# A change to a kernel

A Trainium2 kernel in raw Bass. Each change is traced through the code before it is run; then its result is given, and at the end why.

## The inputs

From the reference program:

~~~python
D_MODEL = 1024
BATCH = 1
SEQ = 256
DEPTH = 2
N_MIXERS = 2
PLE_DIM = 256
FFN_HIDDEN = ((8 * D_MODEL // 3 + 255) // 256) * 256
DA_HEADS = 8
DA_HEAD_DIM = D_MODEL // (2 * DA_HEADS)
Q_BLOCK = 128
NA_HEADS = 16
NA_HEAD_DIM = D_MODEL // NA_HEADS
GRID_W = 64
NA_KR = 8
NA_KC = 16
NORM_EPS = 1e-6
SUBLN_EPS = 1e-5
DEPTH_2 = 1
N_META = 16
D_MIX = D_MODEL
HEAD_DIM = 64
D_ATTN = D_MIX // 2
N_ATTN_HEADS = D_ATTN // HEAD_DIM
D_CONV = D_MIX - D_ATTN
N_CONV_GROUPS = D_CONV // HEAD_DIM
CONV_WIDTH = 3
D_FF = 4 * D_MODEL
EPS = 1e-5
NEG_INF = -1e30
D_IN_PROJ = 3 * D_ATTN + N_ATTN_HEADS + 3 * D_CONV
_drawn_inputs = setup_inputs
def setup_inputs(seed=0):
    out = dict(first_inputs(seed))
    for name, value in second_inputs(seed + 1).items():
        if name != "x":
            out[name + "_2"] = value
    return out
def setup_inputs(seed=0):
    import zlib
    import numpy as np
    out = dict(_drawn_inputs(seed))
    spreads = {}
    factors = {'norm_ple': 4.416,
     'da_lambda_k1': 8.0,
     'da_lambda_q2': 8.0,
     'out_norm_g_2': 3.834,
     'norm_mlp_g_2': 3.586,
     'final_norm_g_2': 2.697}
    for name, (base, spread) in spreads.items():
        noise = np.random.default_rng([zlib.crc32(name.encode()), seed]).standard_normal(out[name].shape)
        drawn = base * np.exp(spread * noise) if base else spread * noise
        out[name] = __import__('jax').numpy.asarray(drawn.astype(out[name].dtype))
    for name, factor in factors.items():
        out[name] = (out[name] * factor).astype(out[name].dtype)
    return out
~~~

## The kernel

This version passes the check below. Parts that the changes do not touch are left out, as marked.

~~~python
import math
from contextlib import ExitStack
import concourse.bass as bass
from concourse import mybir
ALU = mybir.AluOpType
ACT = mybir.ActivationFunctionType
F32 = mybir.dt.float32
F32R = mybir.dt.float32r
I32 = mybir.dt.int32
AX_X = mybir.AxisListType.X
P = 128
D = 1024
S = 256
TB = S // P
# ... lines 15 to 20 stand in the diff
LAYERS = 2
FFN = 2816
# ... lines 23 to 27 left out
MASKED = -1e30
GRID = 64
# ... lines 30 to 35 stand in the diff
        self.place = {k: n + 1 for n, k in enumerate(keys)}
        assert len(self.place) == len(keys)
    def nth(self, *key):
        return self.place[key]
def two_blocks_kernel(nc, t, out):
    ctx = ExitStack()
    with ctx:
        def sb(name, shape, dt=F32):
            return ctx.enter_context(nc.sbuf_tensor(name, shape, dt))
# ... lines 45 to 47 left out
        def add_cols(w, n0, halves=(0, 1)):
            wv = w.rearrange("(k p) n -> p k n", p=P)
            for kh in halves:
                units.append([(0, 512, wv[:, 4 * kh:4 * kh + 4, n0:n0 + 512])])
# ... lines 52 to 58 left out
        first = {}
        ffn_shape = {}
        for l in range(LAYERS):
            wqkv = t["da_w_qkv"][0] if l == 0 else t["na_w_qkv"][0]
            wo = t["da_w_o"][0] if l == 0 else t["na_w_o"][0]
# ... lines 64 to 71 left out
            n_it = FFN // 256
# ... lines 73 to 87 left out
        for part in "qkvbcu":
            first["in", part] = len(units)
# ... lines 90 to 103 stand in the diff
                add_rows(t["w_ff2_2"][0], 4 * (j - 1) + 2)
        NU = len(units)
        raw = sb("raw", [P, RAW, UNIT])
        wh = sb("wh", [P, RING, UNIT], F32R)
# ... lines 108 to 115 stand in the diff
        k_reg = kb_reg[:, 0:2176]
        b_reg = kb_reg[:, 2176:2176 + 16 * NEAR]
        v_reg = sb("v_reg", [P, 2048])
        ah = sb("ah", [P, 1024], F32R)
        al = sb("al", [P, 1024], F32R)
        p_in = sb("p_in", [P, 512])
        prob = sb("prob", [P, 3, 512])
        pt = sb("pt", [P, 2, 512])
        ident = sb("ident", [P, P])
# ... lines 125 to 131 left out
        r_sq = sb("r_sq", [P, 6, 2])
# ... lines 133 to 145 left out
        bank = [ctx.enter_context(nc.psum_tensor(f"bank{i}", [P, 512], F32)) for i in range(8)]
        q_t = q_reg[:, :].rearrange("p (g s) -> p g s", g=8)
        k_t = k_reg[:, 0:2048].rearrange("p (g s) -> p g s", g=8)
        pp = k_reg[:, 0:2048].rearrange("p (b n) -> p b n", b=TB)
# ... lines 150 to 152 left out
        e_s = q_reg[:, 0:1024].rearrange("p (b n) -> p b n", b=TB)
        a_s = v_reg[:, 0:1024].rearrange("p (b n) -> p b n", b=TB)
# ... lines 155 to 186 left out
        wf_h = ah[:, :].rearrange("p (k m) -> p k m", k=KD)
        wf_l = al[:, :].rearrange("p (k m) -> p k m", k=KD)
# ... lines 189 to 195 stand in the diff
        TURNS = []
# ... lines 197 to 203 stand in the diff
        for n in NORMS:
            if n == "fin1":
# ... lines 206 to 213 stand in the diff
        ATT = [(l, i) for l in range(3) for i in range(16)]
        ITS = [(l, j, b) for l in range(3) for j in range(ffn_shape[l][0]) for b in range(2)]
# ... lines 216 to 218 left out
        s_used = sem("unit_used")
        sumsq = Order(sem("sumsq"), SQ)
        normed = Order(sem("normed"), NRM)
        rooted = Order(sem("rooted"), [(n,) for n in LATER if n != "mix1"])
        turned = Order(sem("turned"), TURNS)
        turned_hi = Order(sem("turned_hi"), TURNS)
        turned_lo = Order(sem("turned_lo"), TURNS)
# ... lines 226 to 228 left out
        diag_ready = Order(sem("diag_ready"), [("mix1",), ("mix2",)])
        r_spread = Order(sem("r_spread"), [("mix1",), ("mix2",)])
        r_ready = Order(sem("r_ready"), [("mix1",), ("mix2",)])
# ... lines 232 to 243 left out
        heads = Order(sem("heads"), [(0, c, b) for c in range(2) for b in range(2)] + [(2, 1), (2, 0)])
        emb_turned = Order(sem("emb_turned"), [(l,) for l in range(2)])
        emb_hi = Order(sem("emb_hi"), [(l,) for l in range(2)])
        emb_lo = Order(sem("emb_lo"), [(l,) for l in range(2)])
        pp_done = Order(sem("pp_done"), [(l,) for l in range(2)])
# ... lines 249 to 262 stand in the diff
        act_a = Order(sem("act_a"), ITS)
        a_turned = Order(sem("a_turned"), ITS)
        a_hi = Order(sem("a_hi"), ITS)
        a_lo = Order(sem("a_lo"), ITS)
# ... lines 267 to 301 left out
        def used(eng, u):
            eng.wait_ge(s_used, u + 1)
        def wait(eng, order, *key):
            eng.wait_ge(order.sem, order.nth(*key))
        def turn_bank(name, b, c):
            if (name, c) == ("att2", 1):
                return bank[2 + b]
# ... lines 309 to 314 stand in the diff
        @block.sync
        def _(sp):
            for b in range(TB):
                sp.dma_start(h[:, b, :], t["x"][0].rearrange("(b p) n -> p b n", p=P)[:, b, :]).then_inc(s_x[b], 16)
            for i in range(NU):
                if i >= RAW:
                    sp.wait_ge(s_lo, i - RAW + 1)
                dst = raw[:, i % RAW, :]
                dst = dst.rearrange("p (k n) -> p k n", n=1024 if units[i][0][1] == 1024 else 512)
                for c0, c1, src in units[i]:
                    sp.dma_start(dst[:, :, c0:c1], src).then_inc(s_raw[i % RAW], 16)
            for b in range(TB):
                wait(sp, normed, "fin2", b, 1)
# ... lines 328 to 335 left out
        def _(pool):
# ... lines 337 to 428 left out
        def _(act):
# ... lines 430 to 443 left out
            def square(name, b, c, junk, src=h):
                i = 4 * NORMS.index(name) + 2 * b + c
                nc.scalar.activation(junk, src[:, b, 512 * c:512 * c + 512], ACT.Square, scale=D ** -0.5,
                                     accum_out=stat[:, i:i + 1]).then_inc(sumsq.sem, 1)
            def squares_and_turns(stage, name, c):
                for b in range(TB):
                    i = 2 * c + b
                    wait(act, added, stage, c, b)
                    square(name, b, c, prob[:, i, :] if i < 3 else pt[:, 0, :])
                    turn_hi(name, b, c)
            def turn_hi(name, b, c):
                wait(act, turned, name, b, c)
                nc.scalar.activation(xh[:, 4 * c:4 * c + 4, tok(b)],
                                     turn_bank(name, b, c)[:, :].rearrange("p (k s) -> p k s", k=4),
                                     ACT.Copy).then_inc(turned_hi.sem, 1)
# ... lines 459 to 463 left out
            act.dma_start(meta_gain, t["norm_mix_g_2"][0].partition_broadcast(META)).then_inc(s_meta, 16)
# ... lines 465 to 473 left out
            act.wait_ge(s_meta, 32)
            nc.scalar.activation(meta_n, meta_s, ACT.Square, scale=D ** -0.5,
# ... lines 476 to 482 stand in the diff
            def attention_step(l, s):
                if s < 16:
# ... lines 485 to 513 left out
                if l == 0 and 0 <= e < 16 and e % 4 == 3:
                    g = e // 4
                    wait(act, valued, 0, e)
                    nc.scalar.activation(hn[:, :, 256 * g:256 * g + 256],
                                         bank[7][:, :].rearrange("p (b n) -> p b n", b=TB), ACT.Copy).then_inc(o_out0.sem, 1)
# ... lines 519 to 523 left out
                    for b in range(TB):
                        for m in range(2):
                            at, col = P * (2 * b + m), 4 * b + 2 * (g % 2) + m
# ... lines 527 to 529 left out
            def spread_root(name, src):
                wait(act, r_spread, name)
                nc.scalar.activation(r_cols[:, META:T], src[:, 0:S], ACT.Copy).then_inc(r_ready.sem, 1)
            def feed_forward(l):
                n_it, kt, dn = ffn_shape[l]
                name = f"ffn{l}"
# ... lines 536 to 543 stand in the diff
                            wait(act, rooted, name)
                        if b == 0:
                            wait(act, up_done, l, j)
# ... lines 547 to 556 stand in the diff
                        wait(act, a_turned, l, j, b)
                        nc.scalar.activation(ah[:, 0:256 * kt].rearrange("p (k s) -> p k s", s=S)[:, :, b * P:(b + 1) * P],
                                             bank[6 + b][:, 0:kt * P].rearrange("p (k s) -> p k s", s=P),
                                             ACT.Copy).then_inc(a_hi.sem, 1)
                split_to(first["down", l, n_it - 1] + dn + 3)
            for l in range(LAYERS):
# ... lines 563 to 583 left out
                nc.scalar.activation(ah[:, 512:1024], bank[6][:, :], ACT.Copy).then_inc(emb_hi.sem, 1)
# ... lines 585 to 603 left out
                def pp_out(b):
                    if b == 0:
                        if l == 0:
                            act.wait_ge(s_near, 16)
                        wait(act, pp_done, l)
# ... lines 609 to 619 stand in the diff
                for n in range(2):
# ... lines 621 to 624 left out
                    for b in range(TB):
                        if n == 0:
                            wait(act, rooted, name)
                        if b == 0:
                            wait(act, summed, f"gt{l}", n)
                        else:
                            used(act, u + 1)
# ... lines 632 to 638 stand in the diff
                        at = 512 * (2 * n + b)
                        square("mix1" if l == 0 else "fin1", b, n, q_reg[:, at:at + 512])
                    if l == 1:
                        for b in range(TB):
                            wait(act, normed, "fin1", b, n)
                            at = 2 * T + 512 * (2 * n + b)
# ... lines 645 to 652 left out
            nc.scalar.activation(f_e, f_e, ACT.Exp, scale=-1.0).then_inc(s_fe, 1)
# ... lines 654 to 691 left out
            for c in range(2):
                for b in range(TB):
                    wait(act, added, "dn2", c, b)
                    square("fin2", b, c, hn[:, b, 512 * c:512 * c + 512])
        @block.tensor
        def _(pe):
            def unit(u):
                pe.wait_ge(s_lo, u + 1)
                return wh[:, u % RING, :], wl[:, u % RING, :]
            def three(dst, lhs, rhs, start, stop):
                (lh, ll), (rh, rl) = lhs, rhs
                nc.tensor.matmul(dst, lh, rh, start=start, stop=False, skip_group_check=True)
                nc.tensor.matmul(dst, lh, rl, start=False, stop=False, skip_group_check=True)
                return nc.tensor.matmul(dst, ll, rh, start=False, stop=stop, skip_group_check=True)
            def x_of(k, cols):
                return xh[:, k, cols], xl[:, k, cols]
# ... lines 708 to 724 stand in the diff
                        need(name, b, kh)
# ... lines 726 to 737 stand in the diff
                for m in range(4):
                    cleared = shared and m % 2 == 1
                    for k in range(4):
                        ins = three(dst(m), (w_hi[:, k, m * P:(m + 1) * P], w_lo[:, k, m * P:(m + 1) * P]),
                                    x_of(4 * kh + k, cols), kh == 0 and k == 0 and not cleared,
# ... lines 743 to 750 stand in the diff
            def spread_root(name, dst):
                wait(pe, diag_ready, name)
                pe.wait_ge(s_ident, 3)
                nc.tensor.matmul(dst[:, 0:S], ones[:, :], diag, start=True, stop=True).then_inc(r_spread.sem, 1)
            def pair(first_bank):
                return lambda m: bank[first_bank + m // 2][:, 256 * (m % 2):256 * (m % 2) + 256]
            def attention_step(l, s):
                if s < 16:
# ... lines 759 to 769 left out
                    else:
# ... lines 771 to 774 left out
                        dst = bank[4 + s % 2]
                        nc.tensor.matmul(dst[:, 0:n], minus[:, g, :], f_c[:, 0:n], start=True, stop=False).then_inc(s_pe, 1)
# ... lines 777 to 802 left out
                if 0 <= i < 16:
# ... lines 804 to 809 left out
                    if l == 0:
                        dst = bank[7][:, 256 * b + P * (g % 2):256 * b + P * (g % 2) + P]
# ... lines 812 to 814 left out
                    elif l == 1:
                        for m in range(2):
                            hd = 2 * g + m
                            dst = bank[7][:, 256 * b + 64 * (hd % 4):256 * b + 64 * (hd % 4) + 64]
# ... lines 819 to 822 left out
                    else:
                        dst = bank[7][:, 256 * b + 64 * (g % 4):256 * b + 64 * (g % 4) + 64]
# ... lines 825 to 827 left out
                        ins = nc.tensor.matmul(dst, pt[0:META, b, 256:384], v_meta[:, 64 * g:64 * g + 64],
                                               start=False, stop=True)
                    ins.then_inc(valued.sem, 1)
# ... lines 831 to 873 stand in the diff
                    ins = nc.tensor.transpose(bank[6][:, META * k:META * k + META], meta_n[:, k * P:(k + 1) * P],
                                              ident[0:META, 0:META])
                ins.then_inc(turned.sem, 1)
            pe.wait_ge(s_ident, 1)
            for l in range(LAYERS):
# ... lines 879 to 885 stand in the diff
                        if i >= 2:
                            wait(pe, (q_ready, k_ready, v_ready)[(i - 2) % 3], l, (i - 2) // 3)
# ... lines 888 to 896 stand in the diff
                        if l == 0 and i == 0:
# ... lines 898 to 914 left out
                def wo_units(kh):
                    for n in range(2):
                        yield from tokens_unit(first["wo", l] + 2 * kh + n, kh, (bank[n], bank[2 + n]), f"att{l}", 0, 1,
                                               signal=summed.sem)
                def head_turns(c):
                    for b in range(TB):
                        if l == 0:
                            wait(pe, heads, 0, c, b)
# ... lines 923 to 934 left out
                run(tokens_unit(first["wo", l] + 2, 1, (bank[0], bank[2]), f"att{l}", 0, 1, signal=summed.sem))
                last = tokens_unit(first["wo", l] + 3, 1, (bank[1], bank[3]), f"att{l}", 0, 1, signal=summed.sem)
# ... lines 937 to 941 left out
                w_hi, w_lo = (w.rearrange("p (k n) -> p k n", k=2) for w in unit(first["pp", l]))
# ... lines 943 to 969 stand in the diff
                if kh == 0:
                    spread_root("mix2", bank[2])
            pe.wait_ge(s_wf, 2)
            for k in range(KD):
                ins = three(bank[3][:, 0:T], (wf_h[:, k, :], wf_l[:, k, :]), x_of(k, every), k == 0, k == KD - 1)
            ins.then_inc(s_fdone, 1)
# ... lines 976 to 982 stand in the diff
                for i, part in enumerate("bcu"):
# ... lines 984 to 999 left out
            for s in range(SLOTS - 2, 19):
                attention_step(2, s)
                if s == 14:
                    pe.wait_ge(s_y, 1)
                    for b in range(TB):
                        for m in range(4):
                            ins = nc.tensor.transpose(bank[b][:, m * P:(m + 1) * P], y_s[:, m, b * P:(b + 1) * P],
                                                      ident[:, :])
                    ins.then_inc(s_yturned, 1)
                if s == 17:
# ... lines 1010 to 1023 stand in the diff
            own = [0]
# ... lines 1025 to 1029 left out
            def split_to(n):
                while split[0] < min(n, NU):
                    i = split[0]
                    dve.wait_ge(s_hi, i + 1)
                    nc.vector.tensor_tensor(wl[:, i % RING, :], raw[:, i % RAW, :],
                                            wh[:, i % RING, :].bitcast(F32), ALU.subtract).then_inc(s_lo, 1)
# ... lines 1036 to 1048 left out
            def gain_there(i):
                if i == 0:
                    dve.wait_ge(s_gain_first, 16)
                else:
# ... lines 1053 to 1059 stand in the diff
                r_ = rstd[:, 2 * i:2 * i + 2]
                inv_root(r_, root_x[:, :])
                return r_
            def first_root(b, eps):
                wait(dve, sumsq, "mix0", b, 1)
# ... lines 1065 to 1068 left out
            def norm(name, b, r_):
# ... lines 1070 to 1072 left out
                for c in range(2):
                    cols = slice(512 * c, 512 * c + 512)
                    nc.vector.scalar_tensor_tensor(out=hn[:, b, cols], in0=h[:, b, cols],
                                                   scalar=r_, in1=gains[:, i % 2, cols], op0=ALU.mult,
# ... lines 1077 to 1083 stand in the diff
                                        ALU.mult).then_inc(normed.sem, 1)
            def late_roots(name, eps, factor):
                i = LATER.index(name)
# ... lines 1087 to 1094 left out
            def turn_lo(name, b, c):
                wait(dve, turned_hi, name, b, c)
                dst = (slice(None), slice(4 * c, 4 * c + 4), tok(b))
                nc.vector.tensor_tensor(xl[dst], turn_bank(name, b, c)[:, :].rearrange("p (k s) -> p k s", k=4),
                                        xh[dst].bitcast(F32), ALU.subtract).then_inc(turned_lo.sem, 1)
            def turns_lo(name, c):
# ... lines 1101 to 1107 stand in the diff
                                                bank[2 * b + n][:, :], ALU.add).then_inc(added.sem, 1)
# ... lines 1109 to 1116 stand in the diff
                        wait(dve, summed, stage, n)
                    else:
                        used(dve, units_of[n])
                return done
# ... lines 1121 to 1169 left out
            def head_norms(c):
                if c == 0:
                    dve.wait_ge(s_small, 16 * 7)
                for b in range(TB):
                    for m in range(4):
                        dst = hn[:, b, 512 * c + P * m:512 * c + P * (m + 1)]
                        at = 8 * c + 4 * b + m
                        ins = nc.vector.scalar_tensor_tensor(out=dst, in0=dst, scalar=hst[:, at:at + 1],
                                                             in1=sub_gain[:, :], op0=ALU.mult, op1=ALU.mult)
                    ins.then_inc(heads.sem, 1)
# ... lines 1180 to 1187 left out
            def second_head_norms(c, gain):
                for b in range(TB):
                    half = hn[:, b, 512 * c:512 * c + 512]
                    dst = half.rearrange("p (h d) -> p h d", h=8)
# ... lines 1192 to 1196 left out
                ins.then_inc(heads.sem, 1)
            def feed_forward(l):
                n_it, kt, dn = ffn_shape[l]
                name = f"ffn{l}"
                i_ = LATER.index(name)
# ... lines 1202 to 1223 stand in the diff
                        wait(dve, a_hi, l, j, b)
                        v = (slice(None), slice(None), slice(b * P, (b + 1) * P))
                        nc.vector.tensor_tensor(al[:, 0:256 * kt].rearrange("p (k s) -> p k s", s=S)[v],
                                                bank[6 + b][:, 0:kt * P].rearrange("p (k s) -> p k s", s=P),
                                                ah[:, 0:256 * kt].bitcast(F32).rearrange("p (k s) -> p k s", s=S)[v],
                                                ALU.subtract).then_inc(a_lo.sem, 1)
                u = first["down", l, n_it - 1] + dn
                split_to(u + 3)
                def done(n, b):
                    if (n, b) == (1, 1):
                        used(dve, u - 1)
                    else:
                        wait(dve, summed, f"dn{l}", n, b)
# ... lines 1237 to 1244 left out
            wait(dve, sumsq, "meta", 0, 0)
            dve.wait_ge(s_meta, 32)
            link(nc.vector.tensor_scalar(stat[0:META, 40:41], stat[0:META, 40:41], EPS_2, None, ALU.add))
            inv_root(rstd[0:META, 20:21], stat[0:META, 40:41])
            nc.vector.scalar_tensor_tensor(out=meta_n, in0=meta_s, scalar=rstd[0:META, 20:21], in1=meta_gain,
# ... lines 1250 to 1257 stand in the diff
                                                     scale=1.0, scalar=0.0, op0=ALU.mult, op1=ALU.add,
                                                     accum_out=lam[:, m:m + 1])
# ... lines 1260 to 1270 left out
            nc.vector.tensor_scalar(lam[:, 0:1], lam[:, 2:3], lam[:, 3:4], LAM_INIT, ALU.subtract, ALU.add).then_inc(s_lamr, 1)
# ... lines 1272 to 1441 left out
            for s in range(SLOTS - 2, 19):
# ... lines 1443 to 1469 left out
                if s == 17:
                    turns_lo("att2", 1)
            second_head_stats(0, head_s)
# ... lines 1473 to 1479 stand in the diff
                norm("fin2", b, r_[:, b:b + 1])
LAM_INIT = 0.8 - 0.6 * math.exp(-0.3 * 0)
LATER = ["ffn0", "ple0", "mix1", "ffn1", "ple1", "ffn2"]
# ... lines 1483 to 1497 left out
~~~

## The check

Each version is built for the chip and then run in the instruction-level simulator with its race detector on. The run must end, and the outputs must be finite and agree with the reference within bounds. A version can fail by a data race, a semaphore race, a deadlock, NaN or inf, wrong values, a read of memory that it has not written, or a refusal by the build. The simulator fills memory that was never written with NaN and refuses most reads of bytes that still belong to an earlier tile. The race detector takes semaphore waits and drains, with what follows from them, as order. Queue order serves between TensorE's matmuls and transposes, except in the row-tile case below; on another engine it does not order a compute instruction's write after an earlier compute instruction's read, whatever the distance. It also counts as data races, when nothing orders them, two engines on one PSUM bank and 32-partition quadrant, reads included; two matmuls from different row tiles of one tiling mode into one bank and quadrant; and two Pool instructions in which different Q7 cores both read or both write the same 16 partitions, the cores being counted from each operand's start partition. A wait on an engine's compute instruction covers its earlier compute instructions. Most reads of SBUF or PSUM bytes last written under another tensor's name are refused, padding included.

## Change 1, to the kernel above

~~~diff
--- before.py
+++ after.py
@@ -15,6 +15,8 @@
 META = 16
 T = META + S
 KD = D // P
+X0 = 64
+XP = X0 + S
 UNIT = 2048
 RAW = 4
 RING = 4
@@ -30,6 +32,8 @@
 KR, KC = 8, 16
 NEAR = 384
 RUN = 5 * 31 + 64
+def halves(name):
+    return (1, 0) if name in ("wo2", "ffn2") else (0, 1)
 class Order:
     def __init__(self, sem, keys):
         self.sem = sem
@@ -90,14 +94,14 @@
             add_cols(w_in, col_of[part])
         first["wo", 2] = len(units)
         for kh in (1, 0):
-            for n in range(2):
+            for n in halves("wo2"):
                 add_cols(t["w_out_2"][0], n * 512, (kh,))
         n_it = FF2 // 512
         ffn_shape[2] = (n_it, 4, 2)
         for j in range(n_it + 1):
             if j < n_it:
                 first["up", 2, j] = len(units)
-                add_cols(t["w_ff1_2"][0], j * 512)
+                add_cols(t["w_ff1_2"][0], j * 512, halves("ffn2") if j == 0 else (0, 1))
             if j >= 1:
                 first["down", 2, j - 1] = len(units)
                 add_rows(t["w_ff2_2"][0], 4 * (j - 1))
@@ -108,8 +112,8 @@
         wl = sb("wl", [P, RING, UNIT], F32R)
         h = sb("h", [P, TB, D])
         hn = sb("hn", [P, TB, D])
-        xh = sb("xh", [P, KD, T], F32R)
-        xl = sb("xl", [P, KD, T], F32R)
+        xh = sb("xh", [P, KD, XP], F32R)
+        xl = sb("xl", [P, KD, XP], F32R)
         gains = sb("gains", [P, 2, D])
         q_reg = sb("q_reg", [P, 2048])
         kb_reg = sb("kb_reg", [P, 2176 + 16 * NEAR])
@@ -189,7 +193,7 @@
         meta_s = k_reg[0:META, 0:D]
         meta_n = k_reg[0:META, D:2 * D]
         def tok(b):
-            return slice(META + b * P, META + (b + 1) * P)
+            return slice(X0 + b * P, X0 + (b + 1) * P)
         NORMS = ["mix0", "ffn0", "ple0", "mix1", "ffn1", "ple1", "fin1", "mix2", "ffn2", "fin2"]
         BC = [(b, c) for b in range(2) for c in range(2)]
         CB = [(b, c) for c in range(2) for b in range(2)]
@@ -197,7 +201,7 @@
         for l in range(3):
             TURNS += [(f"mix{l}", *k) for k in CB] + ([("meta", 0, 0)] if l == 0 else [])
             TURNS += [(f"att{l}", b, c) for c in ((0, 1) if l < 2 else (1, 0)) for b in range(2)]
-            TURNS += [(f"ffn{l}", *k) for k in CB]
+            TURNS += [(f"ffn{l}", b, c) for c in halves(f"ffn{l}") for b in range(2)]
             if l < 2:
                 TURNS += [(f"ple{l}", *k) for k in CB]
         SQ, NRM = [], []
@@ -206,8 +210,9 @@
                 SQ += [(m, b, c) for c in range(2) for m in ("fin1", "mix2") for b in range(2)]
                 NRM += [(m, b, c) for c in range(2) for b in range(2) for m in ("fin1", "mix2")]
             elif n != "mix2":
-                SQ += [(n, *k) for k in (BC if n == "mix0" else CB)]
-                NRM += [(n, *k) for k in (CB if n in LATER else BC)]
+                cb = [(b, c) for c in halves(n) for b in range(2)]
+                SQ += [(n, *k) for k in (BC if n == "mix0" else cb)]
+                NRM += [(n, *k) for k in (cb if n in LATER else BC)]
             if n == "mix0":
                 SQ.append(("meta", 0, 0))
                 NRM.append(("meta", 0, 0))
@@ -249,14 +254,15 @@
         pp_ready = Order(sem("pp_ready"), [(l, b) for l in range(2) for b in range(2)])
         SUMS = []
         for l in range(3):
-            SUMS += [(f"wo{l}", 0), (f"wo{l}", 1), (f"dn{l}", 0, 0), (f"dn{l}", 0, 1), (f"dn{l}", 1, 0)]
+            SUMS += [(f"wo{l}", n) for n in halves(f"wo{l}")]
+            SUMS += [(f"dn{l}", 0, 0), (f"dn{l}", 0, 1), (f"dn{l}", 1, 0)]
             SUMS += [(f"gt{l}", 0), (f"gt{l}", 1)] if l < 2 else []
         summed = Order(sem("summed"), SUMS)
         gate_e = Order(sem("gate_e"), [(l, n, b) for l in range(2) for n in range(2) for b in range(2)])
         RES = []
         for l in range(3):
             for stage in ("wo", "dn", "gt")[:3 if l < 2 else 2]:
-                RES += [(f"{stage}{l}", n, b) for n in range(2) for b in range(2)]
+                RES += [(f"{stage}{l}", n, b) for n in halves(f"{stage}{l}") for b in range(2)]
         added = Order(sem("added"), RES)
         up_done = Order(sem("up_done"), [(l, j) for l in range(3) for j in range(ffn_shape[l][0])])
         act_e = Order(sem("act_e"), ITS)
@@ -309,6 +315,10 @@
             if name in ("att0", "att1") and c == 0:
                 return bank[b]
             return bank[6 + b]
+        def up_bank(j, b):
+            return bank[2 * b] if j == 0 else bank[4 + b]
+        def pp_bank(b, n):
+            return bank[4 + n] if b == 0 else bank[2 * n]
         SLOTS = 12
         GROUP = (4, 4, 8)
         block = ctx.enter_context(nc.Block())
@@ -476,7 +486,7 @@
                                  accum_out=stat[0:META, 40:41]).then_inc(sumsq.sem, 1)
             split_to(4)
             wait(act, turned, "meta", 0, 0)
-            nc.scalar.activation(xh[:, :, 0:META], bank[6][:, 0:P].rearrange("p (k s) -> p k s", k=KD),
+            nc.scalar.activation(xh[:, :, X0 - META:X0], bank[6][:, 0:P].rearrange("p (k s) -> p k s", k=KD),
                                  ACT.Copy).then_inc(turned_hi.sem, 1)
             act.wait_ge(s_lamr, 1)
             nc.scalar.activation(lam[:, 2:4], lam[:, 0:2], ACT.Exp).then_inc(s_lamr, 1)
@@ -536,8 +546,8 @@
                 for j in range(n_it):
                     u = first["up", l, j]
                     if j == 0:
-                        squares_and_turns(f"wo{l}", name, 0)
-                        squares_and_turns(f"wo{l}", name, 1)
+                        for c in halves(name):
+                            squares_and_turns(f"wo{l}", name, c)
                     split_to(u + 2 + 3)
                     for b in range(TB):
                         if j == 0:
@@ -547,10 +557,10 @@
                         else:
                             used(act, u + 1)
                         if l < 2:
-                            ins = nc.scalar.activation(e_s[:, b, 0:256], bank[4 + b][:, 0:256], ACT.Tanh,
+                            ins = nc.scalar.activation(e_s[:, b, 0:256], up_bank(j, b)[:, 0:256], ACT.Tanh,
                                                        scale=r_half[:, LATER.index(name), b:b + 1])
                         else:
-                            ins = nc.scalar.activation(e_s[:, b, :], bank[4 + b][:, :], ACT.Relu)
+                            ins = nc.scalar.activation(e_s[:, b, :], up_bank(j, b)[:, :], ACT.Relu)
                         ins.then_inc(act_e.sem, 1)
                     split_to(u + 2 + (dn if j else 0) + 3)
                     for b in range(TB):
@@ -609,11 +619,11 @@
                     else:
                         used(act, first["pp", l])
                     for n in range(2):
-                        ins = nc.scalar.activation(pp[:, b, 512 * n:512 * n + 512], bank[4 + n][:, :], ACT.Copy, scale=0.5)
+                        ins = nc.scalar.activation(pp[:, b, 512 * n:512 * n + 512], pp_bank(b, n)[:, :], ACT.Copy, scale=0.5)
                     ins.then_inc(pp_ready.sem, 1)
-                pp_out(0)
                 wait(act, sumsq, f"ffn{l}", 1, 1)
                 squares_and_turns(f"dn{l}", name, 0)
+                pp_out(0)
                 pp_out(1)
                 squares_and_turns(f"dn{l}", name, 1)
                 split_to(first["gate", l] + 4)
@@ -632,7 +642,7 @@
                             wait(act, sumsq, name, 1, 1)
                         if n == 1:
                             wait(act, added, f"gt{l}", 0, b)
-                        nc.scalar.activation(prob[:, b, :], bank[2 * b if n == 0 else 4 + b][:, :], ACT.Tanh,
+                        nc.scalar.activation(prob[:, b, :], bank[2 * b + 1 if n == 0 else 4 + b][:, :], ACT.Tanh,
                                              scale=r_half[:, LATER.index(name), b:b + 1]).then_inc(gate_e.sem, 1)
                     for b in range(TB):
                         wait(act, added, f"gt{l}", n, b)
@@ -708,17 +718,19 @@
             def need(name, b, c):
                 wait(pe, turned_lo, name, b, c)
             def turn(name, b, c):
-                if c == 1 and not name.startswith("att"):
-                    need(name, b, 0)
+                if c == halves(name)[1] and not name.startswith("att"):
+                    need(name, b, 1 - c)
                 for k in range(4):
                     ins = nc.tensor.transpose(turn_bank(name, b, c)[:, k * P:(k + 1) * P],
                                               hn[:, b, (4 * c + k) * P:(4 * c + k + 1) * P], ident[:, :])
                 ins.then_inc(turned.sem, 1)
+            def norm_turn(name, b, c):
+                wait(pe, normed, name, b, c)
+                turn(name, b, c)
             def norm_turns(name, c):
                 for b in range(TB):
-                    wait(pe, normed, name, b, c)
-                    turn(name, b, c)
-            def tokens_unit(u, kh, banks, name, first_kh, last_kh, cols=(tok(0), tok(1)), signal=None):
+                    norm_turn(name, b, c)
+            def tokens_unit(u, kh, banks, name, first_kh, last_kh, cols=(tok(0), tok(1)), signal=None, fine=False):
                 w_hi, w_lo = (w.rearrange("p (k n) -> p k n", k=4) for w in unit(u))
                 for b, c in enumerate(cols):
                     if name and b < TB:
@@ -726,12 +738,14 @@
                     for k in range(4):
                         ins = three(banks[b][:, :], x_of(4 * kh + k, c), (w_hi[:, k, :], w_lo[:, k, :]),
                                     kh == first_kh and k == 0, kh == last_kh and k == 3)
+                        if fine and k < 3:
+                            yield
                     if b == len(cols) - 1:
                         ins.then_inc(s_used, 1)
                     elif b == 0 and kh == last_kh and signal:
                         ins.then_inc(signal, 1)
                     yield
-            def features_unit(u, kh, dst, shared, cols, name):
+            def features_unit(u, kh, dst, shared, cols, name, fine=False):
                 w_hi, w_lo = (w.rearrange("p (k n) -> p k n", k=4) for w in unit(u))
                 for b in range(TB):
                     need(name, b, kh)
@@ -743,8 +757,12 @@
                                     kh == 1 and k == 3)
                     if m == 3:
                         ins.then_inc(s_used, 1)
-                    if m % 2 == 1:
+                    if fine or m % 2 == 1:
                         yield
+            def first_unit(steps, name, spots):
+                for at, _ in enumerate(steps):
+                    if at in spots:
+                        norm_turn(name, spots.index(at), halves(name)[1])
             def run(steps):
                 for _ in steps:
                     pass
@@ -831,43 +849,52 @@
             def feed_forward(l):
                 n_it, kt, dn = ffn_shape[l]
                 name = f"ffn{l}"
-                for j in range(n_it + 1):
+                def a_turn(j, b):
+                    wait(pe, act_a, l, j, b)
+                    if j >= 1:
+                        wait(pe, a_lo, l, j - 1, b)
+                    for k in range(kt):
+                        ins = nc.tensor.transpose(bank[6 + b][:, k * P:(k + 1) * P],
+                                                  a_s[:, b, k * P:(k + 1) * P], ident[:, :])
+                    ins.then_inc(a_turned.sem, 1)
+                def up(j, at):
+                    banks = [up_bank(j, b) for b in range(TB)]
+                    order = halves(name) if j == 0 else (0, 1)
+                    return tokens_unit(first["up", l, j] + at, order[at], banks, name, *order, signal=up_done.sem,
+                                       fine=(j, at) == (0, 0))
+                for b in range(TB):
+                    wait(pe, added, f"wo{l}", halves(name)[0], b)
+                first_unit(up(0, 0), name, (1, 4))
+                run(up(0, 1))
+                for j in range(1, n_it + 1):
                     if j < n_it:
-                        if j >= 1:
+                        if j >= 2:
                             for b in range(TB):
                                 wait(pe, act_a, l, j - 1, b)
-                        u = first["up", l, j]
-                        run(tokens_unit(u, 0, (bank[4], bank[5]), name, 0, 1, signal=up_done.sem))
-                        if j == 0:
-                            norm_turns(name, 1)
-                        run(tokens_unit(u + 1, 1, (bank[4], bank[5]), name, 0, 1, signal=up_done.sem))
-                    if j >= 1:
-                        for d in range(dn):
-                            w_hi, w_lo = (w.rearrange("p (k n) -> p k n", k=2) for w in unit(first["down", l, j - 1] + d))
-                            last = j == n_it and d == dn - 1
-                            parts = [(b, k, n) for b in range(TB) for k in range(2) for n in range(2)]
-                            if last:
-                                parts = [(b, k, n) for n in range(2) for b in range(TB) for k in range(2)]
-                            for at, (b, k, n) in enumerate(parts):
-                                if d == 0:
-                                    wait(pe, a_lo, l, j - 1, b)
-                                cols = slice(S * (2 * d + k) + b * P, S * (2 * d + k) + (b + 1) * P)
-                                ins = three(bank[2 * b + n][:, :], (ah[:, cols], al[:, cols]),
-                                            (w_hi[:, k, 512 * n:512 * n + 512], w_lo[:, k, 512 * n:512 * n + 512]),
-                                            j == 1 and d == 0 and k == 0, last and k == 1)
-                                if at == 7:
-                                    ins.then_inc(s_used, 1)
-                                elif last and k == 1:
-                                    ins.then_inc(summed.sem, 1)
-                    if j < n_it:
-                        for b in range(TB):
-                            wait(pe, act_a, l, j, b)
-                            if j >= 1:
+                        run(up(j, 0))
+                        if j == 1:
+                            for b in range(TB):
+                                a_turn(0, b)
+                        run(up(j, 1))
+                    for d in range(dn):
+                        w_hi, w_lo = (w.rearrange("p (k n) -> p k n", k=2) for w in unit(first["down", l, j - 1] + d))
+                        last = j == n_it and d == dn - 1
+                        parts = [(b, k, n) for b in range(TB) for k in range(2) for n in range(2)]
+                        if last:
+                            parts = [(b, k, n) for n in range(2) for b in range(TB) for k in range(2)]
+                        for at, (b, k, n) in enumerate(parts):
+                            if d == 0:
                                 wait(pe, a_lo, l, j - 1, b)
-                            for k in range(kt):
-                                ins = nc.tensor.transpose(bank[6 + b][:, k * P:(k + 1) * P],
-                                                          a_s[:, b, k * P:(k + 1) * P], ident[:, :])
-                            ins.then_inc(a_turned.sem, 1)
+                            cols = slice(S * (2 * d + k) + b * P, S * (2 * d + k) + (b + 1) * P)
+                            ins = three(bank[2 * b + n][:, :], (ah[:, cols], al[:, cols]),
+                                        (w_hi[:, k, 512 * n:512 * n + 512], w_lo[:, k, 512 * n:512 * n + 512]),
+                                        j == 1 and d == 0 and k == 0, last and k == 1)
+                            if at == 7:
+                                ins.then_inc(s_used, 1)
+                            elif last and k == 1:
+                                ins.then_inc(summed.sem, 1)
+                            if j < n_it and d == dn - 1 and at % 4 == 3:
+                                a_turn(j, b)
             def meta_turn():
                 wait(pe, normed, "meta", 0, 0)
                 for k in range(KD):
@@ -879,7 +906,7 @@
                 mix = f"mix{l}"
                 if l == 0:
                     norm_turns(mix, 0)
-                x_cols = slice(META, T)
+                x_cols = slice(X0, XP)
                 def qkv_units(c):
                     for part in range(3):
                         i = 3 * c + part
@@ -888,9 +915,9 @@
                         u = first["qkv", l, c, part]
                         b0 = 2 * (i % 2)
                         for kh in range(2):
-                            if i == 0 and kh == 1:
-                                norm_turns(mix, 1)
-                            if part < 2:
+                            if i == 0 and kh == 0:
+                                first_unit(features_unit(u, 0, pair(b0), True, x_cols, mix, fine=True), mix, (1, 2))
+                            elif part < 2:
                                 yield from features_unit(u + kh, kh, pair(b0), True, x_cols, mix)
                             else:
                                 yield from tokens_unit(u + kh, kh, (bank[b0], bank[b0 + 1]), mix, 0, 1)
@@ -943,27 +970,27 @@
                 for b in range(TB):
                     if b == 1:
                         norm_turns(name, 0)
-                        wait(pe, pp_ready, l, 0)
                     for n in range(2):
                         for k in range(2):
                             cols = slice(512 + S * k + b * P, 512 + S * k + (b + 1) * P)
-                            ins = three(bank[4 + n][:, :], (ah[:, cols], al[:, cols]),
+                            ins = three(pp_bank(b, n)[:, :], (ah[:, cols], al[:, cols]),
                                         (w_hi[:, k, 512 * n:512 * n + 512], w_lo[:, k, 512 * n:512 * n + 512]),
                                         k == 0, k == 1)
                     ins.then_inc(pp_done.sem if b == 0 else s_used, 1)
                 norm_turns(name, 1)
                 for n in range(2):
+                    if n == 1:
+                        wait(pe, pp_ready, l, 0)
                     for kh in range(2):
                         steps = tokens_unit(first["gate", l] + 2 * n + kh, kh,
-                                            (bank[0], bank[2]) if n == 0 else (bank[4], bank[5]),
+                                            (bank[1], bank[3]) if n == 0 else (bank[4], bank[5]),
                                             name, 0, 1, signal=summed.sem)
                         if n == 1 and kh == 1:
                             next(steps)
                             norm_turns(f"mix{l + 1}", 0)
                         run(steps)
-            every, x_cols = slice(0, T), slice(META, T)
-            run(features_unit(first["in", "q"], 0, pair(0), True, x_cols, "mix2"))
-            norm_turns("mix2", 1)
+            every, x_cols = slice(X0 - META, XP), slice(X0, XP)
+            first_unit(features_unit(first["in", "q"], 0, pair(0), True, x_cols, "mix2", fine=True), "mix2", (1, 2))
             run(features_unit(first["in", "q"] + 1, 1, pair(0), True, x_cols, "mix2"))
             for kh in range(2):
                 run(features_unit(first["in", "k"] + kh, kh, lambda m: bank[4 + m][:, 0:T], False, every, "mix2"))
@@ -976,7 +1003,7 @@
             wait(pe, q_scaled, 2, 0)
             for kh in range(2):
                 run(tokens_unit(first["in", "v"] + kh, kh, (bank[0], bank[1], bank[2]), "mix2", 0, 1,
-                                (tok(0), tok(1), slice(0, P))))
+                                (tok(0), tok(1), slice(X0 - META, X0 - META + P))))
             wait(pe, k_ready, 2, 0)
             pe.wait_ge(s_consts2, 2)
             def bcu_units():
@@ -1010,14 +1037,18 @@
                     wait(pe, heads, 2, 1)
                     for b in range(TB):
                         turn("att2", b, 1)
-            for n in range(2):
-                run(tokens_unit(first["wo", 2] + n, 1, (bank[n], bank[n + 2]), "att2", 1, 0))
-            wait(pe, heads, 2, 0)
-            for b in range(TB):
-                turn("att2", b, 0)
-            for n in range(2):
-                run(tokens_unit(first["wo", 2] + 2 + n, 0, (bank[n], bank[n + 2]), "att2", 1, 0, signal=summed.sem))
-            norm_turns("ffn2", 0)
+            wo_banks = [(bank[n], bank[n + 2]) for n in halves("wo2")]
+            run(tokens_unit(first["wo", 2], 1, wo_banks[0], "att2", 1, 0))
+            for at, _ in enumerate(tokens_unit(first["wo", 2] + 1, 1, wo_banks[1], "att2", 1, 0, fine=True)):
+                if at == 4:
+                    wait(pe, heads, 2, 0)
+                    for b in range(TB):
+                        turn("att2", b, 0)
+            run(tokens_unit(first["wo", 2] + 2, 0, wo_banks[0], "att2", 1, 0, signal=summed.sem))
+            last = tokens_unit(first["wo", 2] + 3, 0, wo_banks[1], "att2", 1, 0, signal=summed.sem)
+            next(last)
+            norm_turns("ffn2", halves("ffn2")[0])
+            run(last)
             feed_forward(2)
         @block.vector
         def _(dve):
@@ -1053,7 +1084,7 @@
                     dve.wait_ge(s_gain[i % 2], 16 * ((i + 1) // 2))
             def row_roots(name, eps):
                 i = NORMS.index(name)
-                wait(dve, sumsq, name, 1, 1)
+                wait(dve, sumsq, name, 1, halves(name)[1])
                 parts = stat[:, 4 * i:4 * i + 4].rearrange("p (b c) -> p b c", b=TB)
                 link(nc.vector.scalar_tensor_tensor(out=root_x[:, :], in0=parts[:, :, 0], scalar=eps, in1=parts[:, :, 1],
                                                     op0=ALU.add, op1=ALU.add))
@@ -1077,7 +1108,7 @@
                                                    op1=ALU.mult).then_inc(normed.sem, 1)
             def scale_half(name, b, c, src=h, dst=hn):
                 i = NORMS.index(name)
-                if b == 0 and c == 0:
+                if b == 0 and c == halves(name)[0]:
                     gain_there(i)
                 cols = slice(512 * c, 512 * c + 512)
                 nc.vector.tensor_tensor(dst[:, b, cols], src[:, b, cols], gains[:, i % 2, cols],
@@ -1101,7 +1132,8 @@
                 for b in range(TB):
                     turn_lo(name, b, c)
             def add_scale(stage, name, done):
-                for n in range(2):
+                first_n, last_n = halves(stage)
+                for n in (first_n, last_n):
                     for b in range(TB):
                         done(n, b)
                         nc.vector.tensor_tensor(h[:, b, 512 * n:512 * n + 512], h[:, b, 512 * n:512 * n + 512],
@@ -1109,8 +1141,8 @@
                         if name:
                             wait(dve, added, stage, n, b)
                             scale_half(name, b, n)
-                        if stage in ("wo0", "wo1") and (n, b) == (1, 0):
-                            turns_lo(name, 0)
+                        if stage in ("wo0", "wo1", "wo2") and (n, b) == (last_n, 0):
+                            turns_lo(name, first_n)
             def done_half(stage, units_of):
                 def done(n, b):
                     if b == 0:
@@ -1202,22 +1234,20 @@
                 for j in range(n_it):
                     u = first["up", l, j]
                     if j == 0:
-                        if l == 2:
-                            turns_lo(name, 0)
-                        turns_lo(name, 1)
+                        turns_lo(name, halves(name)[1])
                         late_roots(name, EPS if l < 2 else EPS_2, 0.5 if l < 2 else 1.0)
                     split_to(u + 2 + (1 if j == 0 else 3))
                     for b in range(TB):
                         wait(dve, act_e, l, j, b)
                         if l < 2:
                             link(nc.vector.scalar_tensor_tensor(out=e_s[:, b, 256:512], in0=e_s[:, b, 0:256], scalar=1.0,
-                                                                in1=bank[4 + b][:, 0:256], op0=ALU.add, op1=ALU.mult))
+                                                                in1=up_bank(j, b)[:, 0:256], op0=ALU.add, op1=ALU.mult))
                             nc.vector.scalar_tensor_tensor(out=a_s[:, b, 0:256], in0=e_s[:, b, 256:512],
-                                                           scalar=r_sq[:, i_, b:b + 1], in1=bank[4 + b][:, 256:512],
+                                                           scalar=r_sq[:, i_, b:b + 1], in1=up_bank(j, b)[:, 256:512],
                                                            op0=ALU.mult, op1=ALU.mult).then_inc(act_a.sem, 1)
                         else:
                             nc.vector.scalar_tensor_tensor(out=a_s[:, b, :], in0=e_s[:, b, :],
-                                                           scalar=r_sq[:, i_, b:b + 1], in1=bank[4 + b][:, :],
+                                                           scalar=r_sq[:, i_, b:b + 1], in1=up_bank(j, b)[:, :],
                                                            op0=ALU.mult, op1=ALU.mult).then_inc(act_a.sem, 1)
                     split_to(u + 2 + (dn if j else 0) + 3)
                     for b in range(TB):
@@ -1250,8 +1280,8 @@
                                            op0=ALU.mult, op1=ALU.mult).then_inc(normed.sem, 1)
             split_to(4)
             wait(dve, turned_hi, "meta", 0, 0)
-            nc.vector.tensor_tensor(xl[:, :, 0:META], bank[6][:, 0:P].rearrange("p (k s) -> p k s", k=KD),
-                                    xh[:, :, 0:META].bitcast(F32), ALU.subtract).then_inc(turned_lo.sem, 1)
+            nc.vector.tensor_tensor(xl[:, :, X0 - META:X0], bank[6][:, 0:P].rearrange("p (k s) -> p k s", k=KD),
+                                    xh[:, :, X0 - META:X0].bitcast(F32), ALU.subtract).then_inc(turned_lo.sem, 1)
             dve.wait_ge(s_lamv, 64)
             for m in range(2):
                 ins = nc.vector.tensor_tensor_reduce(out=lam_out, in0=lams[:, 2 * m, :], in1=lams[:, 2 * m + 1, :],
@@ -1473,7 +1503,7 @@
             second_head_norms(0, head_g)
             turns_lo("att2", 0)
             split_to(first["wo", 2] + 2 + 4)
-            add_scale("wo2", "ffn2", done_half("wo2", [first["wo", 2] + 2, first["wo", 2] + 3]))
+            add_scale("wo2", "ffn2", done_half("wo2", [first["wo", 2] + 2 + halves("wo2").index(n) for n in range(2)]))
             feed_forward(2)
             r_ = row_roots("fin2", EPS_2)
             for b in range(TB):
~~~

### Trace

1. Hunks in order.
 - X0 = 64 and XP = 320 are added; xh and xl widen from 272 to 320 columns; tok(b) starts at 64. Meta columns move to 48..63 in the ACT copy, the DVE subtract, x_cols, every and the third v tile.
 - halves() gives (1, 0) for "wo2" and "ffn2". The unit list, TURNS, SQ, NRM, SUMS, RES, row_roots, scale_half, add_scale and done_half follow it.
 - up_bank puts the j = 0 up-projection in banks 0 and 2 instead of 4 and 5. pp_bank puts pp b = 1 in banks 0 and 2. Gate n = 0 moves to banks 1 and 3.
 - ACT: pp_out(0) moves after the first ple squares; the feed-forward evacuation reads up_bank.
 - PE: fine steps, norm_turn and first_unit; feed_forward is rewritten; the wait on pp_ready(l, 0) moves; the wo2 tail is reordered.
 - DVE: turns_lo("ffn2", ...) moves into add_scale.

2. Columns. Growth is 48 × 8 × 4 = 1536 B per partition per buffer, 3072 B in all; the total cannot be formed from the printed lines. Are unwritten columns read? `every` is slice(48, 320), 272 columns; meta writes 48..63 and tok writes 64..191 and 192..319. The v tile takes 48..175. Columns 0..47 have no printed reader. This closes.

3. Unit order for layer 2. With wo as the base W, the list becomes W: kh1 n1, W+1: kh1 n0, W+2: kh0 n1, W+3: kh0 n0. PE runs W and W+2 on banks (1, 3), W+1 and W+3 on banks (0, 2). done_half gives n = 0 the unit W+3 and n = 1 the unit W+2. SUMS holds ("wo2", 1) then ("wo2", 0), and PE signals in that order. The up j = 0 units are loaded kh 1 then kh 0, and up(0, at) takes order[at] = 1, 0. first_kh = 1 and last_kh = 0 set start and stop. All counts match.

4. sumsq and roots. ACT squares ffn2 c = 1 first, and SQ agrees. row_roots waits on (b 1, c 0), which is the fourth ffn2 increment. The body of late_roots is left out; the printed row_roots has the right wait for a caller.

5. The pp move, layers 0 and 1. PE writes pp b = 0 in banks 4 and 5, runs norm_turns(ple, 0), then pp b = 1 in banks 0 and 2. Those banks held dn n = 0. Are they free? norm_turns waits on normed(ple, b, 0) for b = 0 and 1, and DVE issues each scale_half after `wait(dve, added, stage, n, b)`, so both reads are over. Gate n = 0 in banks 1 and 3 follows norm_turns(ple, 1), which covers the dn n = 1 reads in the same way. Gate n = 1 in banks 4 and 5 follows `wait(pe, pp_ready, l, 0)`. ACT's pp_out(0) now follows turn_hi(ple, b, 0); PE's turns no longer wait on pp_ready, so there is no cycle. The DVE wait on pp_ready stands in left-out lines, so reuse of banks 0 and 2 by the next layer's qkv is not settled here.

6. mix first_unit. The fine features_unit yields at m = 0..3, and spots (1, 2) turn b = 0 and b = 1 of c = 1 into banks 6 and 7; the matmuls are in banks 0 and 1. turn() has need(name, b, 0) first, which frees banks 6 and 7. This closes.

7. feed_forward, layers 0 and 1. PE waits added(wo, 0, b) for both b before up(0, 0). The wo n = 0 results sit in bank[2b + 0], banks 0 and 2, exactly what up_bank(0, b) overwrites. Closed for these layers. Later, the first down matmul writes banks 0 to 3 after a_lo(l, 0, b); a_lo follows act_a, the last reader of up_bank(0, b). At j = 1 the up goes to banks 4 and 5.

8. feed_forward, layer 2. `wait(pe, added, f"wo{l}", halves(name)[0], b)` becomes added(wo2, 1, b). These cover the DVE reads of bank[2b + 1], banks 1 and 3. But up_bank(0, b) is still bank[2 * b], banks 0 and 2, where wo2 n = 0 lies. Is the n = 0 read ordered by something else?

9. DVE add_scale("wo2") by hand, with first_n = 1 and last_n = 0.
 - (1, 0) reads bank 1; (1, 1) reads bank 3.
 - (0, 0) reads bank 0, waits its added, then does scale_half, raising normed(ffn2, 0, 0).
 - Then turns_lo("ffn2", 1) raises turned_lo(ffn2, 0, 1) and (ffn2, 1, 1).
 - Only then (0, 1): `used(dve, W+3)` and the tensor_tensor reading bank[2], then scale_half raising normed(ffn2, 1, 0).

10. PE up(0, 0) by hand, kh = 1 and fine.
 - b = 0: need(ffn2, 0, 1), then matmuls into bank 0. That need follows added (0, 0), so bank 0 is safe. Yields 0..3 come here; at yield 1, norm_turn(ffn2, 0, 0) waits normed(ffn2, 0, 0) and need(ffn2, 0, 1). Both precede the (0, 1) add.
 - b = 1: need(ffn2, 1, 1), raised in the same turns_lo, also before the (0, 1) add. Then k = 0 issues three() into bank[2] with start true. Only then comes yield 4, where norm_turn(ffn2, 1, 0) waits for normed(ffn2, 1, 0).
 The one wait that would cover the bank 2 read thus stands after the first three matmuls that overwrite it.

11. Can the unit wait order it? unit(u) waits on s_lo for up unit W+4. DVE ran split_to(W + 6) before add_scale, so that count is reached before any wo2 add. The s_used wait is of DVE on PE, the wrong direction. ACT's turned_hi(ffn2, ·, 1) depends on added(wo2, 1, ·) only. No edge runs from the DVE read of bank 2 to the PE write.

12. Consequence. The TensorE write and the VectorE read share bank 2 on all quadrants. The Trainium skill's PSUM page says that two engines on one bank and quadrant are not arbitrated and must be guarded by semaphore by bank. PE has nine b = 0 matmuls to run after yield 1, besides transposes, so in time the read may well finish first and the values come out right; the missing order stays.

13. Remaining places. The wo2 tail is sound for progress: next(last) issues b = 0 of W+3 with its summed signal, norm_turns(ffn2, 1) depends only on the n = 1 adds, then run(last) gives W+3's used. The att2 c = 0 turns go to banks 6 and 7 after heads(2, 0). No cycle appears.

14. Weighing. Columns, units and counts agree. The pp rearrangement holds as far as printed. The unordered pair on bank 2 in layer 2 is present on every schedule, since no chain of waits links the two accesses. The forecast is a data race there, between the first b = 1 matmul of the ffn2 up-projection and the DVE residual add of wo2 (n 0, b 1).

Verdict before the run: it fails with a data race (chance of passing: 5 in 100).

### Result

The version failed with a data race.

~~~text
PsumBankConflict: PSUM bank conflict (core 0): DVE READ(bank2) and the earlier PE WRITE(bank2) both use PSUM bank 2, partitions 0-31, and nothing orders them: the earlier instruction is PE instruction #4317 and engine DVE is only synchronized with PE instructions through #4298.
Prior Instruction I-7197 :  PE Matmult out=[dt.float32@bank2_set:[[512, 128], [1, 512]]] in=[dt.float32r@wh_set:[[8192, 128], [1, 512]], dt.float32r@xl_set+1472:[[2560, 128], [1, 128]]] start_tensor_calc=False stop_tensor_calc=False tile_size=(128, 128) tile_position=(0, 0) 
Current Instruction I-9753 : DVE TensorTensor wait:S[unit_used]>=124 out=[dt.float32@h_set+1024:[[2048, 128], [1, 512]]] in=[dt.float32@h_set+1024:[[2048, 128], [1, 512]], dt.float32@bank2_set:[[512, 128], [1, 512]]] op=AluOpType.add  update:S[added]++1
~~~

## Trying a fix

Step 10 holds: PE #4317 is the third matmul of b = 1, k = 0 (xl+1472 = 4·320+192). DVE's `unit_used`>=124 covers PE only to #4298. `up_bank` must follow `halves(name)[0]`, whose adds PE already awaits; banks 1 and 3 keep the late turn.

~~~diff
--- before.py
+++ after.py
@@ -316,6 +316,6 @@
                 return bank[b]
             return bank[6 + b]
-        def up_bank(j, b):
-            return bank[2 * b] if j == 0 else bank[4 + b]
+        def up_bank(l, j, b):
+            return bank[2 * b + halves(f"ffn{l}")[0]] if j == 0 else bank[4 + b]
         def pp_bank(b, n):
             return bank[4 + n] if b == 0 else bank[2 * n]
@@ -558,8 +558,8 @@
                             used(act, u + 1)
                         if l < 2:
-                            ins = nc.scalar.activation(e_s[:, b, 0:256], up_bank(j, b)[:, 0:256], ACT.Tanh,
+                            ins = nc.scalar.activation(e_s[:, b, 0:256], up_bank(l, j, b)[:, 0:256], ACT.Tanh,
                                                        scale=r_half[:, LATER.index(name), b:b + 1])
                         else:
-                            ins = nc.scalar.activation(e_s[:, b, :], up_bank(j, b)[:, :], ACT.Relu)
+                            ins = nc.scalar.activation(e_s[:, b, :], up_bank(l, j, b)[:, :], ACT.Relu)
                         ins.then_inc(act_e.sem, 1)
                     split_to(u + 2 + (dn if j else 0) + 3)
@@ -859,5 +859,5 @@
                     ins.then_inc(a_turned.sem, 1)
                 def up(j, at):
-                    banks = [up_bank(j, b) for b in range(TB)]
+                    banks = [up_bank(l, j, b) for b in range(TB)]
                     order = halves(name) if j == 0 else (0, 1)
                     return tokens_unit(first["up", l, j] + at, order[at], banks, name, *order, signal=up_done.sem,
@@ -1242,11 +1242,11 @@
                         if l < 2:
                             link(nc.vector.scalar_tensor_tensor(out=e_s[:, b, 256:512], in0=e_s[:, b, 0:256], scalar=1.0,
-                                                                in1=up_bank(j, b)[:, 0:256], op0=ALU.add, op1=ALU.mult))
+                                                                in1=up_bank(l, j, b)[:, 0:256], op0=ALU.add, op1=ALU.mult))
                             nc.vector.scalar_tensor_tensor(out=a_s[:, b, 0:256], in0=e_s[:, b, 256:512],
-                                                           scalar=r_sq[:, i_, b:b + 1], in1=up_bank(j, b)[:, 256:512],
+                                                           scalar=r_sq[:, i_, b:b + 1], in1=up_bank(l, j, b)[:, 256:512],
                                                            op0=ALU.mult, op1=ALU.mult).then_inc(act_a.sem, 1)
                         else:
                             nc.vector.scalar_tensor_tensor(out=a_s[:, b, :], in0=e_s[:, b, :],
-                                                           scalar=r_sq[:, i_, b:b + 1], in1=up_bank(j, b)[:, :],
+                                                           scalar=r_sq[:, i_, b:b + 1], in1=up_bank(l, j, b)[:, :],
                                                            op0=ALU.mult, op1=ALU.mult).then_inc(act_a.sem, 1)
                     split_to(u + 2 + (dn if j else 0) + 3)
~~~

In layer 2 the first up-projection now writes banks 1 and 3, whose DVE reads precede the awaited `added` counts. The down matmuls reuse all four banks only after `a_lo`, which follows the remaining adds and evacuations. Layers 0 and 1 keep banks 0 and 2; counts and space stay unchanged. The main risk is a hidden fault, such as a left-out wait in `late_roots` that likely, but not certainly, goes through `row_roots`. A pass is favoured. Chance of passing: 88 in 100.

The patched version passed the check.

The pass confirms that moving the layer-2 first up-projection to banks 1 and 3 leaves no race that the check finds, and that the outputs agree; the patched version was not run on a chip. The patch cures the fault and gives up nothing of the change: the early start and both turns inside `up(0, 0)` stay. The "must" of the try is too strong: a wait for normed(ffn2, 1, 0) before the first b = 1 matmul would also order the pair, though that version was not run. The forecast guessed at a wait in left-out lines of `late_roots`; the pass shows no fault there, but not the line.

## Why change 1 failed

The deciding rule is that of the Trainium skill's PSUM page: guard by bank and quadrant. The missing order is real. On a chip an overlap would collide, and an earlier write would destroy the sum; how often timing hides this is not run.

In the first kernel the up-projection used banks 4 and 5, and banks 0 to 3 were next written by the down-projection after `a_lo`.

The trace in hindsight. Steps 8 to 11 decided it, and the run bore them out.

Step 1 is wrong to name `x_cols` among the places of the meta columns: it is slice(64, 320), the token columns alone.

Step 12 is false in "nine b = 0 matmuls to run after yield 1": yield 1 comes after k = 1, so six of the twelve are done and six remain. The finding does not rest on it.

Step 5 left the reuse of banks 0 and 2 by the next layer's qkv open, because the DVE lines are left out. The printed lines settle it without them: ACT issues `pp_out(1)`, which reads those banks, before its `turn_hi` for ple, c = 1. `turn_lo` awaits that count, and the gate's kh = 1 units `need` the `turned_lo` that follows, before PE reaches the next qkv. No second fault showed.

To carry over. When a change starts the next stage after only part of the previous one, check for each PSUM bank that the stage overwrites that some wait before the write covers the bank's last read, separately for each layer whose order differs.
